# A change to a kernel

A Trainium2 kernel in Tile. Each change is traced through the code before it is run; then its result is given, and at the end why.

## The inputs

From the reference program:

~~~python
D_MODEL = 2048
BATCH = 1
SEQ = 256
DEPTH = 2
DEC_BATCH = 8
DEC_SEQ = 1
PAST_LEN = 2048
PAGE_SIZE = 128
N_MIXERS = 2
N_CONV_LAYERS = (DEPTH + 1) // N_MIXERS
N_HGRN_LAYERS = DEPTH // N_MIXERS
D_CONV = D_MODEL
CONV_WIDTH = 31
HGRN_EXPAND = 128
HGRN_HEADS = D_MODEL // HGRN_EXPAND
HGRN_DK = HGRN_EXPAND
HGRN_DV = D_MODEL // HGRN_HEADS
CHUNK = 64
D_FF = 5632
FFN_WIDTH = 3
EPS = 1e-6
kernel_name = "hybrid_conformer_hgrn2_convffn_step"
_drawn_inputs = setup_inputs
def setup_inputs(seed: int = 0) -> dict:
    key = jax.random.key(seed)
    ks = jax.random.split(key, 32)
    def nrm(k, shape, scale):
        return jax.random.normal(k, shape, dtype=jnp.float32) * scale
    D = D_MODEL
    return {
        'x_prompt': nrm(ks[0], (BATCH, SEQ, D), 1.0),
        'x_sample': nrm(ks[1], (DEC_BATCH, DEC_SEQ, D), 1.0),
        'state_conv': nrm(ks[2], (N_CONV_LAYERS, DEC_BATCH, CONV_WIDTH - 1, D_CONV), 0.5),
        'state_hgrn': nrm(ks[3], (N_HGRN_LAYERS, DEC_BATCH, HGRN_HEADS, HGRN_DK, HGRN_DV), 0.3),
        'state_ffn': nrm(ks[4], (DEPTH, DEC_BATCH, FFN_WIDTH - 1, 2 * D_FF), 1.0),
        'norm_mix': 1.0 + nrm(ks[5], (DEPTH, D), 0.02),
        'norm_ffn': 1.0 + nrm(ks[6], (DEPTH, D), 0.02),
        'norm_final': 1.0 + nrm(ks[7], (D,), 0.02),
        'conv_w_pw1': nrm(ks[8], (N_CONV_LAYERS, D, 2 * D_CONV), D ** -0.5),
        'conv_b_pw1': nrm(ks[9], (N_CONV_LAYERS, 2 * D_CONV), 0.02),
        'conv_w_dw': nrm(ks[10], (N_CONV_LAYERS, CONV_WIDTH, D_CONV), CONV_WIDTH ** -0.5),
        'conv_b_dw': nrm(ks[11], (N_CONV_LAYERS, D_CONV), 0.02),
        'conv_ln_g': 1.0 + nrm(ks[12], (N_CONV_LAYERS, D_CONV), 0.02),
        'conv_ln_b': nrm(ks[13], (N_CONV_LAYERS, D_CONV), 0.02),
        'conv_w_pw2': nrm(ks[14], (N_CONV_LAYERS, D_CONV, D), D_CONV ** -0.5),
        'conv_b_pw2': nrm(ks[15], (N_CONV_LAYERS, D), 0.02),
        'hgrn_w_q': nrm(ks[16], (N_HGRN_LAYERS, D, HGRN_HEADS * HGRN_DK), D ** -0.5),
        'hgrn_w_f': nrm(ks[17], (N_HGRN_LAYERS, D, HGRN_HEADS * HGRN_DK), D ** -0.5),
        'hgrn_w_i': nrm(ks[18], (N_HGRN_LAYERS, D, HGRN_HEADS * HGRN_DV), D ** -0.5),
        'hgrn_w_g': nrm(ks[19], (N_HGRN_LAYERS, D, D), D ** -0.5),
        'hgrn_w_o': nrm(ks[20], (N_HGRN_LAYERS, D, D), D ** -0.5),
        'hgrn_lb_raw': nrm(ks[21], (N_HGRN_LAYERS, HGRN_HEADS * HGRN_DK), 1.0),
        'hgrn_norm_g': 1.0 + nrm(ks[22], (N_HGRN_LAYERS, D), 0.02),
        'ffn_w_up': nrm(ks[23], (DEPTH, D, 2 * D_FF), D ** -0.5),
        'ffn_w_dw': nrm(ks[24], (DEPTH, FFN_WIDTH, 2 * D_FF), FFN_WIDTH ** -0.5),
        'ffn_b_dw': nrm(ks[25], (DEPTH, 2 * D_FF), 0.02),
        'ffn_w_down': nrm(ks[26], (DEPTH, D_FF, D), D_FF ** -0.5),
    }
def setup_inputs(seed=0):
    import zlib
    import numpy as np
    out = dict(_drawn_inputs(seed))
    spreads = {}
    factors = {'norm_final': 7.904,
     'conv_ln_g': 3.535,
     'conv_ln_b': 3.67,
     'hgrn_norm_g': 22.235,
     'ffn_b_dw': 2.981,
     'norm_ffn': 2.761,
     'conv_b_pw2': 4.614}
    for name, (base, spread) in spreads.items():
        noise = np.random.default_rng([zlib.crc32(name.encode()), seed]).standard_normal(out[name].shape)
        drawn = base * np.exp(spread * noise) if base else spread * noise
        out[name] = __import__('jax').numpy.asarray(drawn.astype(out[name].dtype))
    for name, factor in factors.items():
        out[name] = (out[name] * factor).astype(out[name].dtype)
    return out
~~~

## The kernel

This version passes the check below.

~~~python
from contextlib import ExitStack
from itertools import zip_longest
import concourse.bass as bass
import concourse.tile as tile
from concourse import mybir
from concourse._compat import with_exitstack
F32 = mybir.dt.float32
F32R = mybir.dt.float32r
I32 = mybir.dt.int32
AF = mybir.ActivationFunctionType
ALU = mybir.AluOpType
AX = mybir.AxisListType
PSUM = bass.MemoryType.PSUM
DRAM = bass.MemoryType.DRAM
P = 128
D = 2048
KT = D // P
SEQ = 256
NB = 8
T = SEQ + NB
CW = 31
HEADS = 16
DFF = 5632
FT = DFF // P
CHUNKS = 4
FC = FT // CHUNKS
EPS = 1e-6
LV = [0, 1, 2, 4, 8, 16, 32]
_FIELDS = [
    ("norm_mix", 2 * KT), ("lb_raw", KT), ("b_pw1", 2 * KT), ("b_dw", KT), ("ln_g", KT), ("ln_b", KT), ("b_pw2", KT),
    ("norm_ffn", 2 * KT), ("norm_final", KT), ("hgrn_g", KT), ("w_dw", KT * CW),
    ("ffn_w", 2 * 2 * FT * 3), ("ffn_b", 2 * 2 * FT),
]
COL, NPAR = {}, 0
for _n, _w in _FIELDS:
    COL[_n] = NPAR
    NPAR += _w
NATIVE = {("pw1", n) for n in range(2 * KT)} | {("pw2", 0), ("pw2", 1)}
AHEAD = 2
LOADS = 4
GATE_AFTER = (3, 4, 6, 7, 9, 10, 12, 13, 15)
HGRN, _g = [], 0
for _h in range(HEADS):
    HGRN += [("hf", _h), ("hq", _h), ("hi", _h)]
    if _h in GATE_AFTER:
        HGRN.append(("hg", _g))
        _g += 1
HGRN += [("hg", _h) for _h in range(_g, HEADS)]
@with_exitstack
def kernel_body(ctx: ExitStack, tc: tile.TileContext, a: dict):
    nc = tc.nc
    vec, act, pe = nc.vector, nc.scalar, nc.tensor
    ctx.enter_context(tc.manual_schedule(engines={mybir.EngineType.PE, mybir.EngineType.Activation, mybir.EngineType.DVE}))
    cp = ctx.enter_context(tc.tile_pool(name="cp", bufs=1))
    sp = ctx.enter_context(tc.tile_pool(name="sp", bufs=1))
    wp = ctx.enter_context(tc.tile_pool(name="wp", bufs=3))
    ps = ctx.enter_context(tc.tile_pool(name="ps", bufs=5, space=PSUM))
    def bank(name):
        return ps.tile([P, 512], F32, tag="pt", name=name)
    xall = cp.tile([P, KT, T], F32, tag="x", name="x")
    x = [xall[:, k, :] for k in range(KT)]
    par = cp.tile([P, NPAR], F32, tag="par", name="par")
    cst = cp.tile([P, P + len(LV) * 64], F32, tag="cst", name="cst")
    ones = cp.tile([P, P], F32, tag="ones", name="ones")
    vec.memset(ones, 1.0)
    near = COL["w_dw"]
    nc.sync.dma_start(par[:, :near], a["par"][:, :near])
    ident = cst[:, :P]
    def pcol(name, i):
        c = COL[name] + i
        return par[:, c : c + 1]
    order = []
    for i in range(KT):
        order += [("pw1", i), ("pw1", KT + i)]
    order += [("pw2", i) for i in range(KT)]
    def ffn_order(layer):
        ups = [[(f"up{layer}", j) for f in range(c * FC, c * FC + FC) for j in (f, FT + f)] for c in range(CHUNKS)]
        dns = [[(f"dn{layer}", c * KT + n) for n in range(KT)] for c in range(CHUNKS)]
        seq = ups[0]
        for c in range(1, CHUNKS):
            seq = seq + ups[c] + dns[c - 1]
        return seq + dns[-1]
    order += ffn_order(0)
    order += HGRN
    order += [("ho", i) for i in range(KT)]
    order += ffn_order(1)
    raw, parts = {}, {}
    cnt = dict(load=0, hi=0, lo=0, use=0)
    def depth(key):
        return FC if key[0].startswith("dn") else KT
    def load(between=None):
        if cnt["load"] < len(order):
            key = order[cnt["load"]]
            w = wp.tile([P, KT, P], F32, tag="w", name=f"w_{key[0]}_{key[1]}")
            src = a[key[0]][key[1]].rearrange("p (k m) -> p k m", m=P)
            if between is None:
                nc.sync.dma_start(w[:, : depth(key), :], src)
            else:
                for k in range(0, KT, 4):
                    between(k)
                    nc.sync.dma_start(w[:, k : k + 4, :], src[:, k : k + 4, :])
            raw[key] = w
            cnt["load"] += 1
    def split_hi():
        if cnt["hi"] < len(order):
            key = order[cnt["hi"]]
            cnt["hi"] += 1
            if key in NATIVE:
                parts[key] = (raw.pop(key), None)
                return
            kk = depth(key)
            wh = wp.tile([P, KT, P], F32R, tag="wh", name=f"wh_{key[0]}_{key[1]}")
            act.copy(wh[:, :kk, :], raw[key][:, :kk, :])
            parts[key] = (wh, None)
    def split_lo():
        if cnt["lo"] < len(order):
            key = order[cnt["lo"]]
            cnt["lo"] += 1
            if key in NATIVE:
                return
            kk = depth(key)
            wl = wp.tile([P, KT, P], F32R, tag="wl", name=f"wl_{key[0]}_{key[1]}")
            wh = parts[key][0]
            vec.tensor_tensor(out=wl[:, :kk, :], in0=raw.pop(key)[:, :kk, :], in1=wh.bitcast(F32)[:, :kk, :], op=ALU.subtract)
            parts[key] = (wh, wl)
    def upto(what, fn, i):
        while cnt[what] < min(i, len(order)):
            fn()
    todo = [([], [], []) for _ in range(12)]
    def later(slots, fn, last=False, first=False):
        todo[slots][0 if first else 2 if last else 1].append(fn)
    def turn():
        todo.append(([], [], []))
        return todo.pop(0)
    def flush():
        for _ in range(len(todo)):
            for fns in turn():
                for fn in fns:
                    fn()
    def step(pt, ww, k, last, rhs, full):
        wh, wl = ww
        if wl is None:
            pe.matmul(pt[:, :T], wh[:, k, :], full[k], start=(k == 0), stop=last)
            return
        rh, rl = rhs[k]
        pe.matmul(pt[:, :T], wh[:, k, :], rh, start=(k == 0), stop=False)
        pe.matmul(pt[:, :T], wh[:, k, :], rl, start=False, stop=False)
        pe.matmul(pt[:, :T], wl[:, k, :], rh, start=False, stop=last)
    def slot(keys, rhs, full=None, ahead=AHEAD):
        upto("hi", split_hi, cnt["use"] + len(keys))
        upto("lo", split_lo, cnt["use"] + len(keys))
        pts = []
        for key in keys:
            assert order[cnt["use"]] == key, (order[cnt["use"]], key)
            cnt["use"] += 1
            pts.append((bank(f"p_{key[0]}_{key[1]}"), parts.pop(key)))
        upto("load", load, cnt["use"] - 1 + LOADS)
        for k in range(depth(keys[0])):
            for pt, ww in pts:
                step(pt, ww, k, k == depth(keys[0]) - 1, rhs, full)
        begin, early, late = turn()
        for fn in begin:
            fn()
        upto("hi", split_hi, cnt["use"] + ahead)
        for fn in early:
            fn()
        upto("lo", split_lo, cnt["use"] + ahead)
        for fn in late:
            fn()
        return [pt for pt, _ in pts]
    def rsqrt_steps(y, v, t):
        yi = y.bitcast(I32)
        yield vec.tensor_scalar(out=yi, in0=v.bitcast(I32), scalar1=1, scalar2=None, op0=ALU.arith_shift_right)
        yield vec.tensor_scalar(out=yi, in0=yi, scalar1=-1.0, scalar2=float(0x5F3759DF), op0=ALU.mult, op1=ALU.add)
        for _ in range(3):
            yield vec.tensor_tensor(out=t, in0=v, in1=y, op=ALU.mult)
            yield vec.scalar_tensor_tensor(out=t, in0=t, scalar=-0.5, in1=y, op0=ALU.mult, op1=ALU.mult)
            yield vec.scalar_tensor_tensor(out=y, in0=t, scalar=1.5, in1=y, op0=ALU.add, op1=ALU.mult)
    def rsqrt(y, v, t):
        for _ in rsqrt_steps(y, v, t):
            pass
    class Stats:
        def __init__(self, name):
            self.name, self.n = name, 0
            self.y = sp.tile([P, T], F32, tag="rstd", name=f"rstd_{name}", bufs=2)
        def square(self, src):
            sq = sp.tile([P, T], F32, tag="sq", name=f"sq_{self.name}_{self.n}", bufs=3)
            act.activation(sq, src, AF.Square)
            return sq
        def add(self, sq):
            if self.n == 0:
                self.acc = sp.tile([P, T], F32, tag="acc", name=f"acc_{self.name}")
                self.first = sq
            else:
                vec.tensor_tensor(out=self.acc, in0=self.first if self.n == 1 else self.acc, in1=sq, op=ALU.add)
            self.n += 1
        def finish(self, pt=None):
            if pt is None:
                pt = ps.tile([P, 512], F32, tag="st", name=f"st_{self.name}", bufs=1)
                pe.matmul(pt[:, :T], ones, self.acc, start=True, stop=True)
            v = sp.tile([P, T], F32, tag="nv", name=f"nv_{self.name}")
            t = sp.tile([P, T], F32, tag="nt", name=f"nt_{self.name}")
            vec.tensor_scalar(out=v, in0=pt[:, :T], scalar1=1.0 / D, scalar2=EPS, op0=ALU.mult, op1=ALU.add)
            rsqrt(self.y, v, t)
    def high(k, src, name, scale=None, h=None):
        if h is None:
            h = sp.tile([P, T], F32R, tag=f"h{k}", name=f"h_{name}_{k}")
        if scale is None:
            act.copy(h, src)
        else:
            act.activation(h, src, AF.Identity, scale=scale)
        return h
    def low(k, src, h, name, scale=None, lo=None):
        if lo is None:
            lo = sp.tile([P, T], F32R, tag=f"l{k}", name=f"l_{name}_{k}")
        if scale is None:
            vec.tensor_tensor(out=lo, in0=src, in1=h.bitcast(F32), op=ALU.subtract)
        else:
            vec.scalar_tensor_tensor(out=lo, in0=src, scalar=scale, in1=h.bitcast(F32), op0=ALU.mult, op1=ALU.subtract)
        return h, lo
    def residual(n, pt, st, hl, name, scale, bias=None):
        hold = {}
        def add():
            if bias is None:
                vec.tensor_tensor(out=x[n], in0=x[n], in1=pt[:, :T], op=ALU.add)
            else:
                vec.scalar_tensor_tensor(out=x[n], in0=pt[:, :T], scalar=bias, in1=x[n], op0=ALU.add, op1=ALU.add)
            if st is not None:
                hold["sq"] = st.square(x[n])
            if hl is not None:
                hl.append(high(n, x[n], name, scale(n)))
        def rest():
            if hl is not None:
                hl[n] = low(n, x[n], hl[n], name, scale(n))
            if st is not None:
                st.add(hold["sq"])
        later(0, add)
        later(0, rest, last=True)
    lb = cp.tile([P, KT], F32, tag="lb", name="lb")
    lbc = cp.tile([P, KT], F32, tag="lbc", name="lbc")
    def lower_bounds():
        r = par[:, COL["lb_raw"] : COL["lb_raw"] + KT].unsqueeze(2)
        e = cp.tile([P, KT, 1], F32, tag="e", name="e")
        vec.tensor_reduce(out=lb, in_=r, axis=AX.X, op=ALU.max)
        vec.tensor_tensor(out=e, in0=r, in1=lb.unsqueeze(2), op=ALU.subtract)
        act.activation(e, e, AF.Exp)
        vec.tensor_reduce(out=lb, in_=e, axis=AX.X, op=ALU.add)
        vec.reciprocal(lb, lb)
        vec.tensor_tensor(out=e, in0=e, in1=lb.unsqueeze(2), op=ALU.mult)
        vec.tensor_tensor(out=lb, in0=e[:, :, 0], in1=e[:, :, 0], op=ALU.subtract)
        vec.tensor_scalar(out=lbc, in0=lb, scalar1=-1.0, scalar2=1.0, op0=ALU.mult, op1=ALU.add)
    with ExitStack() as ph:
        gp = ph.enter_context(tc.tile_pool(name="gp", bufs=1))
        cstate = gp.tile([P, KT, CW - 1, NB], F32, tag="cstate", name="cstate")
        lower_bounds()
        load(lambda k: nc.sync.dma_start(xall[:, k : k + 4, :], a["x"][:, k : k + 4, :]))
        upto("load", load, 2)
        nc.sync.dma_start(par[:, near:], a["par"][:, near:])
        upto("load", load, 3)
        nc.sync.dma_start(cstate, a["cs"])
        st = Stats("mix0")
        xr = []
        for k in range(KT):
            sq = st.square(x[k])
            t = sp.tile([P, T], F32, tag=f"h{k}", name=f"xr{k}")
            vec.tensor_scalar(out=t, in0=x[k], scalar1=pcol("norm_mix", k), scalar2=None, op0=ALU.mult)
            st.add(sq)
            xr.append(t)
        csum = gp.tile([P, KT, NB], F32, tag="csum", name="csum")
        ulast = gp.tile([P, KT, CW - 1 + NB], F32, tag="ulast", name="ulast")
        wall = par[:, COL["w_dw"] : COL["w_dw"] + KT * CW].rearrange("p (k j) -> p k j", j=CW)
        def conv_state():
            vec.tensor_tensor(out=cstate, in0=cstate, in1=wall[:, :, : CW - 1].unsqueeze(3).to_broadcast((P, KT, CW - 1, NB)),
                              op=ALU.mult)
            vec.tensor_reduce(out=csum, in_=cstate.rearrange("p k j b -> p k b j"), axis=AX.X, op=ALU.add)
        NM = 4
        c, m = [], {}
        def square(i):
            sq = m["sq", i] = sp.tile([P, T], F32, tag="sq", name=f"sq_ln_{i}", bufs=3)
            act.activation(sq, c[i], AF.Square)
        def summed(i):
            sq = m.pop(("sq", i))
            if i == 0:
                m["d"] = gp.tile([P, T], F32, tag="dsum", name="dsum")
                m["q"] = gp.tile([P, T], F32, tag="qsum", name="qsum")
                vec.tensor_copy(m["d"], c[i])
                vec.tensor_copy(m["q"], sq)
            else:
                vec.tensor_tensor(out=m["d"], in0=m["d"], in1=c[i], op=ALU.add)
                vec.tensor_tensor(out=m["q"], in0=m["q"], in1=sq, op=ALU.add)
        def sigmoid(i, pg):
            sg = m["sg", i] = gp.tile([P, T], F32, tag="sg", name=f"sg{i}", bufs=2)
            if i == 0:
                vec.tensor_tensor(out=sg, in0=pg[:, :T], in1=st.y, op=ALU.mult)
                pg = sg
            act.activation(sg, pg[:, :T], AF.Sigmoid, bias=pcol("b_pw1", KT + i))
        def glu(i, pa):
            sg = m.pop(("sg", i))
            u = gp.tile([P, T], F32, tag="u", name=f"u{i}", bufs=3)
            if i == 0:
                vec.tensor_tensor(out=u, in0=pa[:, :T], in1=st.y, op=ALU.mult)
                pa = u
            vec.scalar_tensor_tensor(out=u, in0=pa[:, :T], scalar=pcol("b_pw1", i), in1=sg, op0=ALU.add, op1=ALU.mult)
            m[i] = u
            ci = gp.tile([P, T], F32, tag=f"c{i}", name=f"c{i}")
            c.append(ci)
            act.activation(ci, u, AF.Identity, scale=pcol("w_dw", i * CW + CW - 1), bias=pcol("b_dw", i))
            act.copy(ulast[:, i, :], u[:, SEQ - CW + 1 :])
        def taps(i, lo, hi):
            u, ci = m[i], c[i]
            if hi == CW - 1:
                part = m["part", i] = gp.tile([P, T], F32, tag="part", name=f"part{i}", bufs=2)
                w = pcol("w_dw", i * CW + CW - 2)
                if i <= NM:
                    vec.memset(part[:, :1], 0.0)
                    vec.tensor_scalar(out=part[:, 1:SEQ], in0=u[:, : SEQ - 1], scalar1=w, scalar2=None, op0=ALU.mult)
                    vec.tensor_copy(part[:, SEQ:], csum[:, i, :])
                else:
                    m0 = m["m0"]
                    vec.scalar_tensor_tensor(out=part[:, 1:SEQ], in0=u[:, : SEQ - 1], scalar=w, in1=m0[:, 1:SEQ],
                                             op0=ALU.mult, op1=ALU.subtract)
                    vec.tensor_scalar(out=part[:, :1], in0=m0[:, :1], scalar1=-1.0, scalar2=None, op0=ALU.mult)
                    vec.tensor_tensor(out=part[:, SEQ:], in0=csum[:, i, :], in1=m0[:, SEQ:], op=ALU.subtract)
                hi -= 1
            for j in range(hi - 1, lo - 1, -1):
                d = CW - 1 - j
                dst = ci if d % 2 == 0 else m["part", i]
                vec.scalar_tensor_tensor(out=dst[:, d:SEQ], in0=u[:, : SEQ - d], scalar=pcol("w_dw", i * CW + j),
                                         in1=dst[:, d:SEQ], op0=ALU.mult, op1=ALU.add)
            if lo == 0:
                vec.tensor_tensor(out=ci, in0=ci, in1=m.pop(("part", i)), op=ALU.add)
                if i > NM:
                    square(i)
        def gathered(i):
            ci = c[i]
            if i == 1:
                m["s"] = sp.tile([P, T], F32, tag="acc", name="s0")
                vec.tensor_tensor(out=m["s"], in0=c[0], in1=c[1], op=ALU.add)
            elif 1 < i < NM:
                vec.tensor_tensor(out=m["s"], in0=m["s"], in1=ci, op=ALU.add)
            if i == NM - 1:
                later(0, centre, last=True)
            if i > NM:
                summed(i)
        def centre():
            pm = ps.tile([P, 512], F32, tag="st", name="pm0", bufs=1)
            pe.matmul(pm[:, :T], ones, m["s"], start=True, stop=True)
            m["m0"] = gp.tile([P, T], F32, tag="m0", name="m0")
            act.mul(m["m0"], pm[:, :T], 1.0 / (NM * P))
        def catch_up():
            for j in range(NM + 1):
                vec.tensor_tensor(out=c[j], in0=c[j], in1=m["m0"], op=ALU.subtract)
                square(j)
                if j > 0:
                    summed(j - 1)
            summed(NM)
        xg = []
        def normalise():
            st.finish()
            for k in range(KT):
                g = gp.tile([P, T], F32, tag=f"xg{k}", name=f"xg{k}")
                vec.tensor_tensor(out=g, in0=xr[k], in1=st.y, op=ALU.mult)
                xg.append(g)
        later(0, normalise, last=True)
        later(2, conv_state, last=True)
        for i in range(KT):
            first = i == 0
            if i == 1:
                nc.sync.dma_start(cst, a["cst"])
                nc.sync.dma_start(a["o_conv_old"], a["cs"][:, :, 1:, :])
            pa, = slot([("pw1", i)], None, xr if first else xg)
            pg, = slot([("pw1", KT + i)], None, xr if first else xg, ahead=AHEAD if i < KT - 1 else 0)
            later(0, lambda i=i, pg=pg: sigmoid(i, pg), first=True)
            later(0, lambda i=i, pa=pa: glu(i, pa))
            later(0, lambda i=i: taps(i, 16, 30), last=True)
            later(1, lambda i=i: taps(i, 3, 16))
            later(2, lambda i=i: taps(i, 0, 3))
            later(2, lambda i=i: gathered(i), last=True)
            if i == NM:
                later(2, catch_up, last=True)
        flush()
        nc.sync.dma_start(a["o_conv_new"], ulast)
        upto("load", load, cnt["use"] + 3)
        upto("hi", split_hi, cnt["use"] + 3)
        mu = gp.tile([P, T], F32, tag="mu", name="mu")
        var = sp.tile([P, T], F32, tag="nv", name="var")
        tmp = sp.tile([P, T], F32, tag="nt", name="tmp")
        rl = sp.tile([P, T], F32, tag="rstd", name="rstd_ln", bufs=2)
        p1 = ps.tile([P, 512], F32, tag="st", name="p_mu", bufs=1)
        pe.matmul(p1[:, :T], ones, m["d"], start=True, stop=True)
        p2 = bank("p_var")
        pe.matmul(p2[:, :T], ones, m["q"], start=True, stop=True)
        act.mul(mu, p1[:, :T], 1.0 / D)
        vec.tensor_tensor(out=tmp, in0=mu, in1=mu, op=ALU.mult)
        vec.tensor_scalar(out=var, in0=p2[:, :T], scalar1=1.0 / D, scalar2=EPS, op0=ALU.mult, op1=ALU.add)
        vec.tensor_tensor(out=var, in0=var, in1=tmp, op=ALU.subtract)
        rsqrt(rl, var, tmp)
        hl = []
        lows = gp.tile([P, KT, T], F32R, tag="cstate", name="lows")
        for i in range(KT):
            vec.tensor_tensor(out=c[i], in0=c[i], in1=mu, op=ALU.subtract)
            vec.tensor_tensor(out=c[i], in0=c[i], in1=rl, op=ALU.mult)
            act.activation(c[i], c[i], AF.Silu, scale=pcol("ln_g", i), bias=pcol("ln_b", i))
            hl.append(high(i, c[i], "ln", h=gp.tile([P, T], F32R, tag=f"xg{i}", name=f"h_ln_{i}")))
        def lowers():
            upto("lo", split_lo, cnt["use"] + 1)
            for i in range(KT):
                hl[i] = low(i, c[i], hl[i], "ln", lo=lows[:, i, :])
        later(0, lowers)
        st = Stats("ffn0")
        nxt = []
        groups = [[0, 1]] + [[n] for n in range(2, KT)]
        for g in groups:
            pts = slot([("pw2", n) for n in g], hl, c)
            for n, pt in zip(g, pts):
                residual(n, pt, st, nxt, "ffn0", lambda k: pcol("norm_ffn", k), pcol("b_pw2", n))
        flush()
        hl = nxt
    def conv_ffn(layer, hl, rs, scale):
        rstd = rs.y
        with ExitStack() as ph:
            fp = ph.enter_context(tc.tile_pool(name="fp", bufs=2))
            f1 = ph.enter_context(tc.tile_pool(name="f1", bufs=1))
            old = [f1.tile([P, 2 * FT, NB], F32, tag=f"old{r}", name=f"old{layer}_{r}") for r in range(2)]
            pre = f1.tile([P, 2 * FT, NB], F32, tag="pre", name=f"pre{layer}")
            new = f1.tile([P, 2 * FT, 2 + NB], F32, tag="new", name=f"new{layer}")
            wv = par[:, COL["ffn_w"] + layer * 2 * FT * 3 : COL["ffn_w"] + (layer + 1) * 2 * FT * 3].rearrange(
                "p (j r) -> p j r", r=3)
            for r in range(2):
                nc.sync.dma_start(old[r], a["fs"][layer, r])
            nc.sync.dma_start(a["o_ffn_old"][layer], old[1])
            def state():
                vec.tensor_tensor(out=pre, in0=old[0], in1=wv[:, :, 0:1].to_broadcast((P, 2 * FT, NB)), op=ALU.mult)
                vec.tensor_tensor(out=old[0], in0=old[1], in1=wv[:, :, 1:2].to_broadcast((P, 2 * FT, NB)), op=ALU.mult)
                vec.tensor_tensor(out=pre, in0=pre, in1=old[0], op=ALU.add)
            later(0, rs.finish, last=True)
            later(0, state, last=True)
            def half(j, which):
                pt, = slot([(f"up{layer}", j)], hl)
                h = fp.tile([P, T], F32, tag="h" + which, name=f"H{layer}_{j}")
                cc = fp.tile([P, T], F32, tag="c" + which, name=f"C{layer}_{j}")
                def evac():
                    vec.tensor_tensor(out=h, in0=pt[:, :T], in1=rstd, op=ALU.mult)
                    act.activation(cc, h, AF.Identity, scale=wv[:, j, 2:3], bias=pcol("ffn_b", layer * 2 * FT + j))
                    act.copy(new[:, j, :], h[:, SEQ - 2 :])
                def conv():
                    for d in (1, 2):
                        vec.scalar_tensor_tensor(out=cc[:, d:SEQ], in0=h[:, : SEQ - d], scalar=wv[:, j, 2 - d : 3 - d],
                                                 in1=cc[:, d:SEQ], op0=ALU.mult, op1=ALU.add)
                    vec.tensor_tensor(out=cc[:, SEQ:], in0=cc[:, SEQ:], in1=pre[:, j, :], op=ALU.add)
                later(0, evac)
                later(1, conv)
                return cc
            def up(f):
                gh = fp.tile([P, T], F32R, tag="gh", name=f"gh{layer}_{f}", bufs=2 * FC)
                gl = fp.tile([P, T], F32R, tag="gl", name=f"gl{layer}_{f}", bufs=2 * FC)
                cg = half(f, "g")
                later(1, lambda: act.activation(cg, cg, AF.Silu))
                cu = half(FT + f, "u")
                def gate():
                    vec.tensor_tensor(out=cu, in0=cg, in1=cu, op=ALU.mult)
                    act.copy(gh, cu)
                later(1, gate)
                later(1, lambda: vec.tensor_tensor(out=gl, in0=cu, in1=gh.bitcast(F32), op=ALU.subtract), last=True)
                return gh, gl
            st = Stats(f"after{layer}")
            nxt = None if scale is None else []
            def down(ch, g):
                end = ch == CHUNKS - 1
                for n in range(KT):
                    pt, = slot([(f"dn{layer}", ch * KT + n)], g)
                    residual(n, pt, st if end else None, nxt if end else None, f"after{layer}", scale)
            prev = None
            for ch in range(CHUNKS):
                g = [up(f) for f in range(ch * FC, ch * FC + FC)]
                if prev is not None:
                    down(ch - 1, prev)
                if ch == CHUNKS - 1:
                    nc.sync.dma_start(a["o_ffn_new"][layer], new)
                prev = g
            down(CHUNKS - 1, prev)
            flush()
            return nxt, st
    hl, st = conv_ffn(0, hl, st, lambda k: pcol("norm_mix", KT + k))
    with ExitStack() as ph:
        hp = ph.enter_context(tc.tile_pool(name="hp", bufs=2))
        h1 = ph.enter_context(tc.tile_pool(name="h1", bufs=1))
        dp = ph.enter_context(tc.tile_pool(name="dp", bufs=2, space=DRAM))
        rstd = st.y
        later(0, st.finish, last=True)
        mask = cst[:, P:].rearrange("p (o n) -> p o n", o=1).to_broadcast((P, 2, len(LV) * 64))
        AT = [h1.tile([P, 2, P], F32, tag=f"AT{i}", name=f"AT{i}") for i in range(2)]
        for t in AT:
            vec.memset(t[64:, :, :64], 0.0)
        gss = h1.tile([P, HEADS, NB], F32, tag="gss", name="gss")
        o2 = h1.tile([P, HEADS, T], F32, tag="o2", name="o2")
        G = {}
        for i in range(8):
            g = G[1 << i] = h1.tile([P, 2, P >> i, 2], F32, tag=f"G{1 << i}", name=f"G{1 << i}")
            vec.memset(g, 1.0)
        def gated_by(b):
            at = G[b][:, 0, 0, 1:]
            n = SEQ // (2 * b)
            return bass.AP(at.tensor, at.offset, [at.ap[0], [2, n], [2 * n - 1, 2]])
        heads = [dict() for _ in range(HEADS)]
        def normal(pt, tag, name):
            z = hp.tile([P, T], F32, tag=tag, name=name)
            vec.tensor_tensor(out=z, in0=pt[:, :T], in1=rstd, op=ALU.mult)
            return z
        def forget(h, pt):
            d = heads[h]
            d["sm"] = hp.tile([P, NB, P], F32, tag="sm", name=f"sm{h}")
            nc.sync.dma_start(d["sm"], a["hs"][h].rearrange("p (b v) -> p b v", b=NB))
            z = normal(pt, "z", f"zf{h}")
            d["qk"] = hp.tile([P, 3, T], F32, tag="qk", name=f"qk{h}")
            k = d["qk"][:, 2, :]
            fs = d["fs"] = hp.tile([P, NB], F32, tag="fs", name=f"fs{h}")
            act.activation(k, z, AF.Sigmoid, scale=-1.0)
            act.activation(z, z, AF.Sigmoid)
            act.activation(k, k, AF.Identity, scale=lbc[:, h : h + 1])
            act.activation(gated_by(1), z[:, :SEQ].rearrange("p (n s) -> p n s", s=2), AF.Identity,
                           scale=lbc[:, h : h + 1], bias=lb[:, h : h + 1])
            act.activation(fs, z[:, SEQ:], AF.Identity, scale=lbc[:, h : h + 1], bias=lb[:, h : h + 1])
        def query(h, pt):
            d = heads[h]
            z = d["zq"] = normal(pt, "z", f"zq{h}")
            act.activation(d["qk"][:, 0, :], z, AF.Sigmoid)
        def doubling(h, lo, hi):
            d = heads[h]
            if lo == 1:
                qk = d["qk"]
                q = qk[:, 0, :]
                vec.tensor_tensor(out=q, in0=d.pop("zq"), in1=q, op=ALU.mult)
                two = lambda t: t[:, :SEQ].rearrange("p (n s) -> p n s", s=2)
                vec.tensor_tensor(out=two(qk[:, 1, :]), in0=two(q), in1=gated_by(1), op=ALU.mult)
                d["R"] = {1: qk[:, 1:3, :]}
            R = d["R"]
            b = lo
            while b < hi:
                n = SEQ // (2 * b)
                g = G[b]
                if 2 * b < SEQ:
                    vec.tensor_tensor(out=gated_by(2 * b), in0=g[:, 0, :, 1].rearrange("p (n s) -> p n s", s=2),
                                      in1=g[:, 1, :, 0].rearrange("p (n s) -> p n s", s=2), op=ALU.mult)
                    R[2 * b] = h1.tile([P, 2, T], F32, tag=f"R{2 * b}", name=f"R{2 * b}_{h}")
                    old, new = (t[:, :, :SEQ].rearrange("p r (n m) -> p r n m", m=b) for t in (R[b], R[2 * b]))
                    vec.tensor_tensor(out=new, in0=old, op=ALU.mult,
                                      in1=g.rearrange("p r n s -> p r (n s)").unsqueeze(3).to_broadcast((P, 2, 2 * n, b)))
                else:
                    K = d["K"] = h1.tile([P, P], F32, tag="K", name=f"K_{h}")
                    vec.tensor_scalar(out=K, in0=R[b][:, 1, :b], scalar1=g[:, 1, 0, 0:1], scalar2=None, op0=ALU.mult)
                b *= 2
        def value(h, pt):
            d = heads[h]
            d["v"] = normal(pt, "v", f"v{h}")
        def flip(h):
            d = heads[h]
            v = d["v"]
            pv = d["pv"] = bank(f"pv{h}")
            for i in range(2):
                pe.transpose(pv[:, i * P : (i + 1) * P], v[:, i * P : (i + 1) * P], ident)
            pe.transpose(pv[:NB, 2 * P : 3 * P], v[:, SEQ:], ident)
        def rows(h):
            d = heads[h]
            pv = d.pop("pv")
            vs = hp.tile([NB, P], F32, tag="vs", name=f"vs{h}", bufs=1)
            act.copy(vs, pv[:NB, 2 * P : 3 * P])
            V = d["V"] = hp.tile([P, 2, P], F32, tag="V", name=f"V{h}", bufs=1)
            act.copy(V, pv[:, : 2 * P].rearrange("p (i v) -> p i v", i=2))
            vd = dp.tile([NB, P], F32, tag="vd", name=f"vd{h}")
            nc.sync.dma_start(vd, vs)
            vb = d["vb"] = hp.tile([P, NB, P], F32, tag="vb", name=f"vb{h}", bufs=1)
            nc.sync.dma_start(vb, vd.rearrange("b v -> (b v)").partition_broadcast(P).rearrange("p (b v) -> p b v", b=NB))
        def scores(h):
            d = heads[h]
            R, qk, K = d["R"], d["qk"], d["K"]
            pl = d["pl"] = ps.tile([P, 2, 512], F32, tag="pl", name=f"pl{h}", bufs=1)
            for l, b in enumerate(LV):
                for hf in range(2):
                    for i in range(2):
                        s = (2 * hf + i) * 64
                        key, query = (qk[:, 2, :], qk[:, 0, :]) if b == 0 else (R[b][:, 1, :], R[b][:, 0, :])
                        pe.matmul(pl[i * 64 : i * 64 + 64, hf, l * 64 : (l + 1) * 64], key[:, s : s + 64], query[:, s : s + 64],
                                  start=True, stop=True)
            pa = d["pa"] = bank(f"pa{h}")
            pe.matmul(pa[:, :P], R[128][:, 1, :P], R[128][:, 0, P:SEQ], start=True, stop=True)
            for hf in range(2):
                s = hf * P
                pe.matmul(pa[:64, P + hf * 64 : P + (hf + 1) * 64], R[64][:, 1, s : s + 64], R[64][:, 0, s + 64 : s + P],
                          start=True, stop=True)
            for i, k in enumerate((K, R[128][:, 1, P:SEQ])):
                pe.transpose(pa[:, (2 + i) * P : (3 + i) * P], k, ident)
        def select(h):
            d = heads[h]
            pa, pl, W = d.pop("pa"), d.pop("pl"), AT[h % 2]
            Kt = d["Kt"] = hp.tile([P, 2, P], F32, tag="Kt", name=f"Kt{h}", bufs=1)
            act.copy(Kt, pa[:, 2 * P :].rearrange("p (i k) -> p i k", i=2))
            act.copy(W[:64, :, 64:], pa[:64, P : 2 * P].rearrange("p (o t) -> p o t", o=2))
            A1 = d["A1"] = hp.tile([P, P], F32, tag="A1", name=f"A1_{h}", bufs=1)
            act.copy(A1, pa[:, :P])
            vec.tensor_tensor(out=pl[:, :, : len(LV) * 64], in0=pl[:, :, : len(LV) * 64], in1=mask, op=ALU.mult)
            lm = pl[:, :, : len(LV) * 64].rearrange("p o (l t) -> p o t l", t=64)
            for i in range(2):
                r = slice(i * 64, i * 64 + 64)
                vec.tensor_reduce(out=W[r, :, r], in_=lm[r], axis=AX.X, op=ALU.add)
        def decay(h):
            d = heads[h]
            fs, sm = d["fs"], d["sm"]
            d["qks"] = hp.tile([P, 2, NB], F32, tag="qks", name=f"qks{h}")
            act.copy(d["qks"], d["qk"][:, 0:3:2, SEQ:])
            for b in range(NB):
                act.activation(sm[:, b, :], sm[:, b, :], AF.Identity, scale=fs[:, b : b + 1])
        def sample_state(h):
            d = heads[h]
            k, sm, vb = d["qks"][:, 1, :], d["sm"], d["vb"]
            for b in range(NB):
                yield vec.scalar_tensor_tensor(out=sm[:, b, :], in0=vb[:, b, :], scalar=k[:, b : b + 1], in1=sm[:, b, :],
                                               op0=ALU.mult, op1=ALU.add)
            nc.sync.dma_start(a["o_hs"][h].rearrange("p (b v) -> p b v", b=NB), sm)
        def outputs(h):
            d = heads[h]
            Kt, V, A1, W = d["Kt"], d["V"], d["A1"], AT[h % 2]
            po = d["po"] = bank(f"po{h}")
            pe.matmul(po[:, 2 * P : 3 * P], Kt[:, 0, :], V[:, 0, :], start=True, stop=False)
            pe.matmul(po[:, 2 * P : 3 * P], Kt[:, 1, :], V[:, 1, :], start=False, stop=True)
            pe.matmul(po[:, P : 2 * P], A1, V[:, 0, :], start=True, stop=False)
            pe.matmul(po[:, P : 2 * P], W[:, 1, :], V[:, 1, :], start=False, stop=True)
            pe.matmul(po[:, :P], W[:, 0, :], V[:, 0, :], start=True, stop=True)
        def sample_outputs(h):
            d = heads[h]
            q, sm, pos = d["qks"][:, 0, :], d["sm"], m["pos"]
            for b in range(NB):
                pe.matmul(pos[:, h * NB + b : h * NB + b + 1], sm[:, b, :], q[:, b : b + 1], start=True, stop=True)
        def squares(h):
            d = heads[h]
            po = d["po"]
            junk = hp.tile([P, P], F32, tag="junk", name=f"junk{h}", bufs=1)
            ss = d["ss"] = hp.tile([P, 2], F32, tag="ss", name=f"ss{h}")
            for i in range(2):
                act.activation(junk, po[:, i * P : (i + 1) * P], AF.Square, accum_out=ss[:, i : i + 1])
            So = hp.tile([P, P], F32, tag="So", name=f"So{h}")
            act.copy(So, po[:, 2 * P : 3 * P])
            nc.sync.dma_start(a["o_hp"][h], So)
        def head_norm(h):
            d = heads[h]
            ss = d["ss"]
            tt = hp.tile([P, 2], F32, tag="tt", name=f"tt{h}")
            d["rr"] = hp.tile([P, 2], F32, tag="rr", name=f"rr{h}")
            vec.tensor_scalar(out=ss, in0=ss, scalar1=1.0 / P, scalar2=EPS, op0=ALU.mult, op1=ALU.add)
            yield from rsqrt_steps(d["rr"], ss, tt)
        def sample_state_and_norm(h):
            for _ in zip_longest(sample_state(h), head_norm(h)):
                pass
        def normed(h):
            d = heads[h]
            po, rr = d.pop("po"), d["rr"]
            on = d["on"] = hp.tile([P, 2, P], F32, tag="on", name=f"on{h}", bufs=1)
            for i in range(2):
                act.activation(on[:, i, :], po[:, i * P : (i + 1) * P], AF.Identity, scale=rr[:, i : i + 1])
        def flop(h):
            d = heads[h]
            on = d["on"]
            pt = d["pot"] = bank(f"pot{h}")
            for i in range(2):
                pe.transpose(pt[:, i * P : (i + 1) * P], on[:, i, :], ident)
        def columns(h):
            act.copy(o2[:, h, :SEQ], heads[h].pop("pot")[:, :SEQ])
            heads[h]["done"] = True
        def gates(h, pt):
            z = heads[h]["zg"] = normal(pt, "z", f"zg{h}")
            s = heads[h]["gs"] = hp.tile([P, T], F32, tag="gsig", name=f"gsig{h}", bufs=2)
            act.activation(s, z, AF.Sigmoid)
        def gated(h):
            assert heads[h]["done"]
            z, s = heads[h]["zg"], heads[h]["gs"]
            vec.scalar_tensor_tensor(out=s, in0=z, scalar=pcol("hgrn_g", h), in1=s, op0=ALU.mult, op1=ALU.mult)
            heads[h]["gated"] = True
            vec.tensor_copy(gss[:, h, :], s[:, SEQ:])
            vec.tensor_tensor(out=o2[:, h, :SEQ], in0=o2[:, h, :SEQ], in1=s[:, :SEQ], op=ALU.mult)
        def sample_squares(lo, hi):
            sq = m["sq"] = hp.tile([P, HEADS * NB], F32, tag="junk", name=f"sample_sq{lo}", bufs=1)
            act.activation(sq[:, lo * NB : hi * NB], m["pos"][:, lo * NB : hi * NB], AF.Square)
        def sample_sum(lo, hi):
            m["ps"] = bank(f"p_so{lo}")
            pe.matmul(m["ps"][:, lo * NB : hi * NB], ones, m["sq"][:, lo * NB : hi * NB], start=True, stop=True)
        def sample_norm(lo, hi):
            c = slice(lo * NB, hi * NB)
            two = hp.tile([P, 2, HEADS * NB], F32, tag="V", name=f"sample_two{lo}", bufs=1)
            r, v = two[:, 0, c], two[:, 1, c]
            vec.tensor_scalar(out=v, in0=m["ps"][:, c], scalar1=1.0 / P, scalar2=EPS, op0=ALU.mult, op1=ALU.add)
            rsqrt(r, v, m["sq"][:, c])
            vec.tensor_tensor(out=o2[:, lo:hi, SEQ:], in0=m["pos"][:, c].rearrange("p (h b) -> p h b", b=NB),
                              in1=r.rearrange("p (h b) -> p h b", b=NB), op=ALU.mult)
        ohl = []
        def parted(last):
            lo, hi = len(ohl), last + 1
            assert all(heads[h]["gated"] for h in range(lo, hi))
            if lo == 0:
                m["his"], m["los"] = [], [h1.tile([P, T], F32R, tag="G1", name="l_o_G")]
                for i in range(1, 8):
                    t = h1.tile([P, 2, T], F32R, tag=f"R{1 << i}", name=f"h_o_{i}")
                    m["his"] += [t[:, j, :] for j in range(2)]
                m["his"] += [hp.tile([P, T], F32R, tag="v", name=f"h_o_v{i}") for i in range(2)]
                for t, n in ("qk", 2), ("sm", 2), ("vb", 1):
                    for i in range(n):
                        t3 = hp.tile([P, 3, T], F32R, tag=t, name=f"l_o_{t}{i}", bufs=n)
                        m["los"] += [t3[:, j, :] for j in range(3)]
            vec.tensor_tensor(out=o2[:, lo:hi, SEQ:], in0=o2[:, lo:hi, SEQ:], in1=gss[:, lo:hi, :], op=ALU.mult)
            for h in range(lo, hi):
                ohl.append(high(h, o2[:, h, :], "o", h=m["his"][h]))
            for h in range(lo, hi):
                ohl[h] = low(h, o2[:, h, :], ohl[h], "o", lo=m["los"][h])
        for name, h in HGRN:
            pt, = slot([(name, h)], hl)
            if (name, h) == ("hf", 0):
                m["pos"] = ps.tile([P, 512], F32, tag="st", name="pos", bufs=1)
            if name == "hf":
                later(0, lambda h=h, pt=pt: forget(h, pt), first=h > 0)
            elif name == "hq":
                later(0, lambda h=h, pt=pt: query(h, pt), first=True)
                later(0, lambda h=h: doubling(h, 1, 4), last=True)
            elif name == "hi":
                end = h == HEADS - 1
                later(0, lambda h=h, pt=pt: value(h, pt), first=True)
                later(0, lambda h=h: doubling(h, 4, SEQ))
                later(1, lambda h=h: flip(h), last=True)
                later(1, lambda h=h: scores(h), last=True)
                later(2, lambda h=h: rows(h), first=True)
                later(2, lambda h=h: select(h))
                later(3, lambda h=h: decay(h))
                later(3, lambda h=h: outputs(h), last=True)
                later(4, lambda h=h: squares(h), first=True)
                later(4, lambda h=h: sample_state_and_norm(h))
                later(4 if end else 5, lambda h=h: sample_outputs(h), last=True)
                later(5, lambda h=h: normed(h), first=end)
                later(5 if end else 6, lambda h=h: flop(h), last=True)
                later(6 if end else 7, lambda h=h: columns(h), first=True)
                if end:
                    for at, lo, hi in (3, 0, HEADS - 1), (5, HEADS - 1, HEADS):
                        later(at, lambda lo=lo, hi=hi: sample_squares(lo, hi), first=True)
                        later(at, lambda lo=lo, hi=hi: sample_sum(lo, hi), last=True)
                        later(at + 1, lambda lo=lo, hi=hi: sample_norm(lo, hi), first=True)
                    for at, i in (4, 5), (5, 9), (6, 12), (7, 14), (8, 15):
                        later(at, lambda i=i: parted(i), last=True)
            else:
                later(0, lambda h=h, pt=pt: gates(h, pt), first=True)
                later(0, lambda h=h: gated(h))
        flush()
        hl = ohl
        st = Stats("ffn1")
        nxt = []
        for k in range(KT):
            pt, = slot([("ho", k)], hl)
            residual(k, pt, st, nxt, "ffn1", lambda k: pcol("norm_ffn", KT + k))
        flush()
        hl = nxt
    _, st = conv_ffn(1, hl, st, None)
    st.finish()
    for k in range(KT):
        vec.scalar_tensor_tensor(out=x[k], in0=x[k], scalar=pcol("norm_final", k), in1=st.y, op0=ALU.mult, op1=ALU.mult)
        if k % 4 == 3:
            nc.sync.dma_start(a["o_y"][:, k - 3 : k + 1, :], xall[:, k - 3 : k + 1, :])
_OUT_SHAPES = {
    "o_y": (P, KT, T),
    "o_conv_old": (P, KT, CW - 2, NB),
    "o_conv_new": (P, KT, CW - 1 + NB),
    "o_hp": (HEADS, P, P),
    "o_hs": (HEADS, P, NB * P),
    "o_ffn_old": (2, P, 2 * FT, NB),
    "o_ffn_new": (2, P, 2 * FT, 2 + NB),
}
def _layout(inputs):
    import numpy as np
    g = {n: np.asarray(v) for n, v in inputs.items()}
    def tiles(w):
        k, n = w.shape
        return np.ascontiguousarray(w.reshape(k // P, P, n // P, P).transpose(2, 1, 0, 3)).reshape(n // P, P, k)
    def chans(v):
        v = v.reshape(-1, P)
        return v.T
    m = {}
    xs = np.concatenate([g["x_prompt"][0], g["x_sample"][:, 0]], axis=0)
    m["x"] = np.ascontiguousarray(xs.T.reshape(KT, P, T).transpose(1, 0, 2))
    m["cs"] = np.ascontiguousarray(g["state_conv"][0].transpose(2, 1, 0).reshape(KT, P, CW - 1, NB).transpose(1, 0, 2, 3))
    m["hs"] = np.ascontiguousarray(g["state_hgrn"][0].transpose(1, 2, 0, 3)).reshape(HEADS, P, NB * P)
    m["fs"] = np.ascontiguousarray(g["state_ffn"].transpose(0, 2, 3, 1).reshape(2, 2, 2 * FT, P, NB).transpose(0, 1, 3, 2, 4))
    m["pw1"] = tiles(g["conv_w_pw1"][0])
    m["pw2"] = tiles(g["conv_w_pw2"][0])
    for n in "qfig":
        m["h" + n] = tiles(g["hgrn_w_" + n][0])
    m["ho"] = tiles(g["hgrn_w_o"][0])
    for i in range(2):
        m[f"up{i}"] = tiles(g["ffn_w_up"][i])
        w = g["ffn_w_down"][i].reshape(CHUNKS, FC, P, KT, P).transpose(0, 3, 2, 1, 4)
        m[f"dn{i}"] = np.ascontiguousarray(w).reshape(CHUNKS * KT, P, FC * P)
    cols = {
        "w_dw": g["conv_w_dw"][0].T.reshape(KT, P, CW).transpose(1, 0, 2).reshape(P, KT * CW),
        "b_pw1": chans(g["conv_b_pw1"]), "b_dw": chans(g["conv_b_dw"]), "ln_g": chans(g["conv_ln_g"]),
        "ln_b": chans(g["conv_ln_b"]), "b_pw2": chans(g["conv_b_pw2"]), "norm_mix": chans(g["norm_mix"]),
        "norm_ffn": chans(g["norm_ffn"]), "norm_final": chans(g["norm_final"]), "hgrn_g": chans(g["hgrn_norm_g"]),
        "lb_raw": chans(g["hgrn_lb_raw"]),
        "ffn_w": g["ffn_w_dw"].transpose(0, 2, 1).reshape(2, 2 * FT, P, 3).transpose(2, 0, 1, 3).reshape(P, -1),
        "ffn_b": chans(g["ffn_b_dw"]),
    }
    m["par"] = np.ascontiguousarray(np.concatenate([cols[n] for n, _ in _FIELDS], axis=1))
    s, t = np.arange(64)[:, None], np.arange(64)[None, :]
    mask = [s == t] + [(s // (2 * v) == t // (2 * v)) & ((s // v) % 2 == 0) & ((t // v) % 2 == 1) for v in LV[1:]]
    mask = np.stack(mask, 1).reshape(64, -1)
    m["cst"] = np.concatenate([np.eye(P), np.concatenate([mask, mask], 0)], axis=1).astype(np.float32)
    return m
def _unpack(r):
    import numpy as np
    y = r["o_y"].transpose(2, 1, 0).reshape(T, D)
    new = r["o_conv_new"].transpose(2, 1, 0).reshape(CW - 1 + NB, D)
    cold = r["o_conv_old"].transpose(3, 2, 1, 0).reshape(NB, CW - 2, D)
    fnew = r["o_ffn_new"].transpose(0, 3, 2, 1).reshape(2, 2 + NB, 2 * DFF)
    fold = r["o_ffn_old"].transpose(0, 3, 2, 1).reshape(2, NB, 2 * DFF)
    out = (
        y[:SEQ][None],
        y[SEQ:][:, None],
        new[: CW - 1][None, None],
        r["o_hp"][None, None],
        fnew[:, None, :2],
        np.concatenate([cold, new[CW - 1 :][:, None]], axis=1)[None],
        r["o_hs"].reshape(HEADS, P, NB, P).transpose(2, 0, 1, 3)[None],
        np.stack([fold, fnew[:, 2:]], axis=2),
    )
    return tuple(np.ascontiguousarray(o) for o in out)
def kernel(**inputs):
    import concourse.bacc as _bacc
    from concourse.bass_utils import run_bass_kernel_spmd as _run
    nc = _bacc.Bacc("TRN2", target_bir_lowering=False, num_devices=1)
    arrays = {f"in_{n}": v for n, v in _layout(inputs).items()}
    aps = {n[3:]: nc.dram_tensor(n, v.shape, mybir.dt.from_np(v.dtype), kind="ExternalInput").ap() for n, v in arrays.items()}
    for n, shape in _OUT_SHAPES.items():
        aps[n] = nc.dram_tensor(n, shape, F32, kind="ExternalOutput").ap()
    with tile.TileContext(nc) as tc:
        kernel_body(tc, aps)
    r = _run(nc, [arrays], core_ids=[0])
    return _unpack(r.results[0])
~~~

## The check

Each version is built for the chip and then run in the instruction-level simulator with its race detector on. The run must end, and the outputs must be finite and agree with the reference within bounds. A version can fail by a data race, a semaphore race, a deadlock, NaN or inf, wrong values, a read of memory that it has not written, or a refusal by the build. The simulator fills memory that was never written with NaN and refuses most reads of bytes that still belong to an earlier tile. Tile gives a tile its slot at its first write; tiles of one tag take their slots in the order in which the code first writes them, while other ready work may be reordered; a deadlock over slots is found when the kernel is built.

## Change 1, to the kernel above

~~~diff
--- before.py
+++ after.py
@@ -678,7 +678,7 @@
             vec.tensor_copy(gss[:, h, :], s[:, SEQ:])
             vec.tensor_tensor(out=o2[:, h, :SEQ], in0=o2[:, h, :SEQ], in1=s[:, :SEQ], op=ALU.mult)
         def sample_squares(lo, hi):
-            sq = m["sq"] = hp.tile([P, HEADS * NB], F32, tag="junk", name=f"sample_sq{lo}", bufs=1)
+            sq = m["sq"] = hp.tile([P, HEADS * NB], F32, tag="ssq", name=f"sample_sq{lo}", bufs=1)
             act.activation(sq[:, lo * NB : hi * NB], m["pos"][:, lo * NB : hi * NB], AF.Square)
         def sample_sum(lo, hi):
             m["ps"] = bank(f"p_so{lo}")
@@ -692,24 +692,27 @@
             vec.tensor_tensor(out=o2[:, lo:hi, SEQ:], in0=m["pos"][:, c].rearrange("p (h b) -> p h b", b=NB),
                               in1=r.rearrange("p (h b) -> p h b", b=NB), op=ALU.mult)
         ohl = []
+        def free_highs():
+            for i in range(1, 8):
+                t = h1.tile([P, 2, T], F32R, tag=f"R{1 << i}", name=f"h_o_R{i}")
+                yield from (t[:, 0, :], t[:, 1, :])
+            for i in range(2):
+                yield hp.tile([P, T], F32R, tag="v", name=f"h_o_v{i}")
+        def free_lows():
+            yield h1.tile([P, T], F32R, tag="G1", name="l_o_G")
+            for tag, n in ("qk", 2), ("sm", 2), ("vb", 1):
+                for i in range(n):
+                    t = hp.tile([P, 3, T], F32R, tag=tag, name=f"l_o_{tag}{i}", bufs=n)
+                    yield from (t[:, j, :] for j in range(3))
+        his, los = free_highs(), free_lows()
         def parted(last):
             lo, hi = len(ohl), last + 1
             assert all(heads[h]["gated"] for h in range(lo, hi))
-            if lo == 0:
-                m["his"], m["los"] = [], [h1.tile([P, T], F32R, tag="G1", name="l_o_G")]
-                for i in range(1, 8):
-                    t = h1.tile([P, 2, T], F32R, tag=f"R{1 << i}", name=f"h_o_{i}")
-                    m["his"] += [t[:, j, :] for j in range(2)]
-                m["his"] += [hp.tile([P, T], F32R, tag="v", name=f"h_o_v{i}") for i in range(2)]
-                for t, n in ("qk", 2), ("sm", 2), ("vb", 1):
-                    for i in range(n):
-                        t3 = hp.tile([P, 3, T], F32R, tag=t, name=f"l_o_{t}{i}", bufs=n)
-                        m["los"] += [t3[:, j, :] for j in range(3)]
             vec.tensor_tensor(out=o2[:, lo:hi, SEQ:], in0=o2[:, lo:hi, SEQ:], in1=gss[:, lo:hi, :], op=ALU.mult)
             for h in range(lo, hi):
-                ohl.append(high(h, o2[:, h, :], "o", h=m["his"][h]))
+                ohl.append(high(h, o2[:, h, :], "o", h=next(his)))
             for h in range(lo, hi):
-                ohl[h] = low(h, o2[:, h, :], ohl[h], "o", lo=m["los"][h])
+                ohl[h] = low(h, o2[:, h, :], ohl[h], "o", lo=next(los))
         for name, h in HGRN:
             pt, = slot([(name, h)], hl)
             if (name, h) == ("hf", 0):
@@ -720,7 +723,6 @@
                 later(0, lambda h=h, pt=pt: query(h, pt), first=True)
                 later(0, lambda h=h: doubling(h, 1, 4), last=True)
             elif name == "hi":
-                end = h == HEADS - 1
                 later(0, lambda h=h, pt=pt: value(h, pt), first=True)
                 later(0, lambda h=h: doubling(h, 4, SEQ))
                 later(1, lambda h=h: flip(h), last=True)
@@ -731,15 +733,15 @@
                 later(3, lambda h=h: outputs(h), last=True)
                 later(4, lambda h=h: squares(h), first=True)
                 later(4, lambda h=h: sample_state_and_norm(h))
-                later(4 if end else 5, lambda h=h: sample_outputs(h), last=True)
-                later(5, lambda h=h: normed(h), first=end)
-                later(5 if end else 6, lambda h=h: flop(h), last=True)
-                later(6 if end else 7, lambda h=h: columns(h), first=True)
-                if end:
-                    for at, lo, hi in (3, 0, HEADS - 1), (5, HEADS - 1, HEADS):
+                later(5, lambda h=h: sample_outputs(h), last=True)
+                later(5, lambda h=h: normed(h))
+                later(6, lambda h=h: flop(h), last=True)
+                later(7, lambda h=h: columns(h), first=True)
+                if h == HEADS - 1:
+                    for at, lo, hi in (3, 0, HEADS - 1), (6, HEADS - 1, HEADS):
                         later(at, lambda lo=lo, hi=hi: sample_squares(lo, hi), first=True)
                         later(at, lambda lo=lo, hi=hi: sample_sum(lo, hi), last=True)
-                        later(at + 1, lambda lo=lo, hi=hi: sample_norm(lo, hi), first=True)
+                        later(at + 1, lambda lo=lo, hi=hi: sample_norm(lo, hi))
                     for at, i in (4, 5), (5, 9), (6, 12), (7, 14), (8, 15):
                         later(at, lambda i=i: parted(i), last=True)
             else:
~~~

### Trace

1. Hunks in order.
   - `sample_squares`: tag "junk" becomes "ssq" (pool hp, bufs=1, 512 B per partition).
   - The eager lists `m["his"]`, `m["los"]` become generators `free_highs`, `free_lows` over tags R2..R128, v, G1, qk, sm, vb. `parted` takes `next(his)`, `next(los)`.
   - `end` goes.
   - For head 15, `sample_outputs` moves from index 4 to 5, `normed` at 5 from first to middle, `flop` from 5 to 6, `columns` from 6 to 7.
   - The second `sample_squares`/`sample_sum` goes from 5 to 6. `sample_norm` moves from first to middle, at 4 and 7.

2. Does the new tag fit? The HGRN phase is nearly full, so it is added up in bytes per partition.
   - cp: 16896 + 5632 (1408 columns) + 2304 + 512 + 192 = 25536.
   - sp: 2112 + 3168 + 3×1056 + 2×16896 = 42240.
   - wp: 9×8192 = 73728.
   - hp: z 2112, qk 6336, fs 64, sm 8192, v 2112, vs 512, V 1024, vb 4096, Kt 1024, A1 512, qks 128, junk 512, ss/tt/rr 48, So 1024, on 1024, gsig 2112, ssq 512 = 31344.
   - h1: AT 2048, gss 512, o2 16896, G 4080, R 14784, K 512 = 38832.
   - Total 211680. Rounding the small tiles up to 32 B adds 160, giving 211840. The Trainium skill's SBUF page gives 224 KiB less 16 KiB of scratch, which is 212992. About 1.1 KiB remains, so it fits, narrowly.

3. Where do the indices land? After slot ("hi",15) come hg8..hg15, eight slots, whose turns are indices 0..7. The first turn of `flush` is index 8. `gates(g)` and `gated(g)` run at index g−7: gate 11 at 4, gate 14 at 7, gate 15 at 8. Head 14's `hi` is three slots earlier, so its own index k is index k−3 here. The `todo` list holds 12 entries and 8 is the largest index used.

4. Do the asserts hold? `parted(5)` at 4 needs gates 0..5, and 11 are past. `parted(9)` at 5 and `parted(12)` at 6 have gates to 12 and 13. `parted(14)` at 7 runs last, after `gated(14)` in the middle of the same turn. `parted(15)` at 8 follows `gated(15)`. `gated` asserts "done": `columns(15)` is at 7 first and `gated(15)` at 8; `columns(14)` is own index 7, which is 4, against `gated(14)` at 7. All hold.

5. Are the sample columns written before they are read? `sample_squares(0, 15)` at 3 first reads pos columns 0..119. `sample_outputs(14)` runs at own index 5, which is 2 last. `sample_squares(15, 16)` at 6 first reads columns 120..127, written by `sample_outputs(15)` at 5 last. `sample_sum` and `sample_norm` use the same column slice, so the unwritten remainder of sample_sq15 is never read. `sample_norm(0)` at 4 middle writes o2's sample part before `parted(5)` at 4 last multiplies it. `sample_norm(15)` at 7 precedes `parted(15)` at 8. Closed.

6. Are `m["sq"]` and `m["ps"]` rebound too early? They are set at 3, consumed at 4, set again at 6 and consumed at 7. Tag ssq with one slot: sample_sq0's last use is the scratch of `rsqrt` at 4, and sample_sq15 is first written at 6. Junk now serves only `squares`, and junk15 follows junk14. No cycle.

7. Do the generators give the same views? `free_highs`: seven R tiles × 2 = 14, plus two v tiles = 16. `free_lows`: G1 is 1, qk 2×3 = 6, sm 2×3 = 6, vb 3, in all 16. Heads 0..15 call `next` once each, so neither runs out. Each inner expression finishes before `t` is rebound. Sizes: 264 words fit G1's 512, 792 fit sm's and vb's 1024, and qk is equal.

8. Is any borrowed slot still held at its first write? Slots are granted at first write, so lazy creation alone moves nothing.
   - G1 and R2, R4, R8 at 4: last read in `doubling` and `scores(15)` at 1.
   - qk at 4: `decay(15)` copies q and k into qks at 3, and `sample_outputs` reads qks.
   - sm, first tile at 5 (heads 7..9): sm14, read by `sample_outputs(14)` at 2 and the o_hs store.
   - sm, second tile at 6 (heads 10..12): sm15, last read by `sample_outputs(15)`, now at 5 last, and its store, issued at 4. Program order puts both before index 6.
   - vb at 7: `sample_state(15)` at 4. v at 7 and 8: `flip(15)` at 1.
   - sample_two0 in tag V at 4: V15 was read by `outputs(15)` at 3 last.
   No write waits on something later on its own engine.

9. Does the five-slot PSUM tag pt lock up? After index 3's late work the live banks are p_hg11, pot14, po15 and p_so0, four. Slot hg12 makes five. Index 4 frees p_hg11 (`gates`), pot14 (`columns`) and p_so0 (`sample_norm`), none needing a later PE instruction, so hg13 gets a bank. po15 lives until `normed` at 5 middle. After index 6: p_hg14, pot15 and p_so15, then hg15, four. pl takes two banks and st one: eight in all. Tag st holds pos until `sample_norm(15)` at 7, and the next st tile comes in the following FFN's `finish`.

10. Could the bank of pos be touched by two engines at once? The PSUM page of the Trainium skill makes any such overlap of one bank × quadrant a collision. `sample_outputs(15)` (PE) is written at 5, after `sample_norm(0)` (DVE) at 4, and `sample_squares(15)` (ACT) after that. Tile orders same-bank pairs across engines. Each pos matmul has `start=True, stop=True`, so clearing bits in the bank spoils no open sum.

11. Does head 15's chain hold? `squares` 4 first on ACT, norm 4 middle on DVE, `normed` 5 middle, `flop` 6 last reading `on`, `columns` 7 first. `rr` exists before `normed`. `end` has no remaining use in this branch; the one in `down` is local.

12. Weighing: head 15's stages now run at the same distances as the other heads', and the tail steps were shifted to match. The riskiest new access is the low of heads 10..12 written into sm15's slot at 6, closed by `later(5, lambda h=h: sample_outputs(h), last=True)`. The remaining doubt is the thin SBUF margin. The forecast is a pass.

Verdict before the run: it passes the check (chance of passing: 87 in 100).

### Result

The version passed the check.

## Why change 1 passed

A near version deadlocked:

~~~text
DeadlockException: Deadlock detected!
Tile junk15_17178 (needed by I-17180, InstActivation from kernel.py::640) is waiting for a slot of tag 'junk' of pool 'hp' (bufs=1); all of that tag's slots are held by sample_sq0_17092.
Tile w_ho_1_17344 (needed by I-17345, InstDMACopy from kernel.py::97) is waiting for a slot of tag 'w' of pool 'wp' (bufs=3); all of that tag's slots are held by w_hg_14_17042, w_hg_15_17127, w_ho_0_17262.
If the tiles on a line above must be live at the same time, raise bufs= for their tag or give some of them another tag.
  line 836, in kernel: with tile.TileContext(nc) as tc:
~~~

From that version to this one (the hunks that bear on the fault; one other is left out):

~~~diff
--- before.py
+++ after.py
@@ -679,5 +679,5 @@
             vec.tensor_tensor(out=o2[:, h, :SEQ], in0=o2[:, h, :SEQ], in1=s[:, :SEQ], op=ALU.mult)
         def sample_squares(lo, hi):
-            sq = m["sq"] = hp.tile([P, HEADS * NB], F32, tag="junk", name=f"sample_sq{lo}", bufs=1)
+            sq = m["sq"] = hp.tile([P, HEADS * NB], F32, tag="ssq", name=f"sample_sq{lo}", bufs=1)
             act.activation(sq[:, lo * NB : hi * NB], m["pos"][:, lo * NB : hi * NB], AF.Square)
         def sample_sum(lo, hi):
~~~

The point most easily broken is turn 4 of the tail, where `squares(15)` needs the one slot of "junk". The new schedule registers `sample_norm(0)` in the middle list, behind `later(4, lambda h=h: sample_state_and_norm(h))`. It is therefore traced on DVE after `head_norm(15)`, and its `rsqrt(r, v, m["sq"][:, c])` still uses sample_sq0 as scratch.

In the near version sample_sq0 also carried tag "junk". The message says that junk15, needed by I-17180, waits for a slot held by sample_sq0. The rest of the cycle is likely, read from the code. The ACT square that writes `ss` waits for the slot. `head_norm(15)` on DVE waits for `ss`. The release of sample_sq0 waits for `sample_norm(0)`, behind it on DVE. The weight tiles stuck on tag "w" are likely a consequence.

`tag="ssq"` keeps it right: junk15 follows only junk14, and sample_sq15 at turn 6 follows the last use of sample_sq0 at turn 4. The kernel before the change shared "junk" safely, because `first=True` put `sample_norm` ahead of `sample_state_and_norm`. The rule is in the message and the code: with `bufs=1`, a new tile waits for the earlier one's last use.

On a chip. No chip run of this version is shown, and a pass in the simulator leaves that open.

The trace in hindsight. Step 6 decided it: it gave ssq its own lifetime, first written at 3, last used at 4, rewritten at 6, and left "junk" to `squares` alone. It did not follow the cycle through `head_norm(15)` that sharing the tag would close, and step 12 called the sm15 slot the riskiest access instead. Step 2's sum recounts to 211680, then 211840 with rounding, leaving about 1 KiB; the passed build settles that doubt. The pass also settles for the build the five-slot bank count of step 9 and the borrowed slots of step 8. No step rested on left-out lines.

To carry over. When a step is moved later in a schedule whose order on the engine is fixed, as `tc.manual_schedule` fixes it here, check each `bufs=1` tile that it still uses: if the tag's next tile must be written first to feed an instruction ahead of that step on its own engine, the slot wait closes a cycle.
